# A change to a kernel

A Trainium2 kernel in Tile. Each change is traced through the code before it is run; then its result is given, and at the end why.

## The inputs

From the reference program:

~~~python
D_MODEL = 2048
BATCH = 1
SEQ = 512
DEPTH = 1
GRID_W = 64
CTX_LEN = 256
D_HGRN = 1024
HGRN_HEADS = 8
HGRN_HEAD_DIM = D_HGRN // HGRN_HEADS
CHUNK = 64
D_POOL = 512
POOL_WINDOWS = (2, 4, 8, 16)
POOL_GROUP = D_POOL // len(POOL_WINDOWS)
D_CONV = 512
D_FF = 5632
D_IN = 5 * D_HGRN + D_POOL + 3 * D_CONV
ALPHA = (2 * DEPTH) ** 0.25
BETA = (8 * DEPTH) ** -0.25
EPS = 1e-6
F_MIN = 1e-30
F32 = jnp.float32
kernel_name = 'hybrid_hgrn2_pool_shortconv_dit'
_first_inputs = setup_inputs
_narrow_inputs = setup_inputs
_drawn_inputs = setup_inputs
def setup_inputs(seed: int = 0):
    key = jax.random.key(seed)
    ks = iter(jax.random.split(key, 24))
    def nrm(shape, s):
        return s * jax.random.normal(next(ks), shape, F32)
    D = D_MODEL
    return {
        'x': nrm((BATCH, SEQ, D), 1.0),
        'c': nrm((BATCH, D), 1.0),
        'ctx': nrm((BATCH, CTX_LEN, D), 1.0),
        'c_ctx': nrm((D,), 1.0),
        'w_ada': nrm((DEPTH, D, 6 * D), 0.5 * D ** -0.5),
        'b_ada': nrm((DEPTH, 6 * D), 0.01),
        'w_in': nrm((DEPTH, D, D_IN), D ** -0.5),
        'lb_logits': nrm((2, DEPTH, D_HGRN), 0.5),
        'hgrn_norm_w': 1.0 + nrm((DEPTH, D_HGRN), 0.02),
        'pool_w': nrm((DEPTH, len(POOL_WINDOWS), POOL_GROUP, POOL_GROUP), POOL_GROUP ** -0.5),
        'pool_scale': 1.0 + nrm((DEPTH, D_POOL), 0.1),
        'conv_w': nrm((DEPTH, 3, D_CONV), 3 ** -0.5),
        'w_out': nrm((DEPTH, D, D), BETA * D ** -0.5),
        'ln1_g': 1.0 + nrm((DEPTH, D), 0.02),
        'ln1_b': nrm((DEPTH, D), 0.02),
        'w_up': nrm((DEPTH, D, 2 * D_FF), D ** -0.5),
        'ffn_conv_w': nrm((DEPTH, 3, D_FF), 3 ** -0.5),
        'ffn_conv_b': nrm((DEPTH, D_FF), 0.01),
        'w_down': nrm((DEPTH, D_FF, D), BETA * D_FF ** -0.5),
        'ln2_g': 1.0 + nrm((DEPTH, D), 0.02),
        'ln2_b': nrm((DEPTH, D), 0.02),
    }
def setup_inputs(seed=0):
    import zlib
    import numpy as np
    out = dict(_first_inputs(seed))
    spreads = {}
    factors = {'ctx': 29.852,
     'c_ctx': 8.0,
     'b_ada': 8.0,
     'hgrn_norm_w': 167.369,
     'pool_scale': 30.467,
     'ln1_g': 22.132,
     'ln1_b': 21.603,
     'ffn_conv_b': 200.0,
     'ln2_g': 23.742,
     'ln2_b': 24.108,
     'w_up': 3.088,
     'ffn_conv_w': 3.788,
     'w_down': 3.095}
    for name, (base, spread) in spreads.items():
        noise = np.random.default_rng([zlib.crc32(name.encode()), seed]).standard_normal(out[name].shape)
        drawn = base * np.exp(spread * noise) if base else spread * noise
        out[name] = jnp.asarray(drawn.astype(out[name].dtype))
    for name, factor in factors.items():
        out[name] = (out[name] * factor).astype(out[name].dtype)
    return out
def setup_inputs(seed=0):
    out = dict(_narrow_inputs(seed))
    wider = {'hgrn_norm_w': 3.13, 'pool_scale': 3.13, 'conv_w': 6.85, 'ln2_g': 3.21, 'ln2_b': 3.18}
    for name, times in wider.items():
        mean = out[name].mean()
        out[name] = (mean + times * (out[name] - mean)).astype(out[name].dtype)
    return out
def setup_inputs(seed=0):
    import zlib
    import numpy as np
    out = dict(_drawn_inputs(seed))
    spreads = {}
    factors = {}
    for name, (base, spread) in spreads.items():
        noise = np.random.default_rng([zlib.crc32(name.encode()), seed]).standard_normal(out[name].shape)
        drawn = base * np.exp(spread * noise) if base else spread * noise
        out[name] = jnp.asarray(drawn.astype(out[name].dtype))
    for name, factor in factors.items():
        out[name] = (out[name] * factor).astype(out[name].dtype)
    return out
~~~

## The kernel

This version passes the check below. Parts that the changes do not touch are left out, as marked.

~~~python
from contextlib import ExitStack
import numpy as np
import concourse.bass as bass
import concourse.tile as tile
from concourse import mybir
from concourse.masks import make_identity
F32 = mybir.dt.float32
F32R = mybir.dt.float32r
U8 = mybir.dt.uint8
AF = mybir.ActivationFunctionType
ALU = mybir.AluOpType
PSUM = bass.MemoryType.PSUM
P = 128
D = 2048
KT = D // P
L = 512
LC = 256
NTT = L // P
H = 8
DH = 1024
DFF = 5632
NFF = DFF // P
ALPHA = 2.0 ** 0.25
EPS = 1e-6
F_MIN = 1e-30
LEVELS = (1, 2, 4, 8, 16, 32, 64)
POOL_WINDOWS = (2, 4, 8, 16)
ADA_BLOCKS = (1, 1, 2, 4, 4, 4)
K_BLOCKS = (1, 1, 2, 4, 4, 4)
AHEAD = 600
SPLIT_PAIRS = 3
PORTIONS = (14, 14, 12, 4)
def vw(ap, dims, off=0):
    return bass.AP(tensor=ap.tensor, offset=ap.offset + off,
                   ap=[list(ap.ap[0])] + [list(d) for d in dims])
# ... lines 36 to 55 left out
class Kernel:
    def __init__(self, ctx, tc, I, out):
        self.tc, self.nc, self.I, self.out = tc, tc.nc, I, out
        self.ctx = ctx
        self.persist = ctx.enter_context(tc.tile_pool(name="persist", bufs=1))
        self.ps = ctx.enter_context(tc.tile_pool(name="ps", bufs=1, space=PSUM))
        self.ahead = 0
    def mmbank(self, name, dt=F32):
        return self.ps.tile([P, 512], dt, name=name, tag="mm", bufs=5)
    def glbank(self, name):
        return self.ps.tile([P, 512], F32, name=name, tag="gl", bufs=3)
    def a2(self, name, dt=F32R, n=512):
        return self.persist.tile([P, n], dt, name=name, tag="a2", bufs=34)
    def wload(self, name, src, n, cols, split=True, lo_engine=None):
        nc = self.nc
        with self.tc.high_priority(offset=self.ahead):
            raw = self.persist.tile([P, n, cols], F32, name=f"wr_{name}", tag="wr", bufs=3)
            nc.sync.dma_start(out=raw, in_=src.rearrange("(k p) c -> p k c", p=P))
            if not split:
                return raw
            hi = self.persist.tile([P, n, cols], F32R, name=f"wh_{name}", tag="wh", bufs=2)
            lo = self.persist.tile([P, n, cols], F32R, name=f"wl_{name}", tag="wl", bufs=2)
            nc.scalar.copy(out=hi, in_=raw)
            (lo_engine or nc.vector).tensor_tensor(out=lo, in0=raw, in1=hi.bitcast(F32), op=ALU.subtract)
        return hi, lo
    def mm3(self, out, st, mv, start, stop):
        mm = self.nc.tensor.matmul
        mm(out=out, lhsT=st[0], rhs=mv[0], start=start, stop=False)
        mm(out=out, lhsT=st[0], rhs=mv[1], start=False, stop=False)
        mm(out=out, lhsT=st[1], rhs=mv[0], start=False, stop=stop)
    def rstd(self, pool, var_ap, name, tag, n=1, scale=None):
        nc = self.nc
        t = pool.tile([P, n], F32, name=f"{name}_e", tag=f"{tag}_e", bufs=2)
        if scale is None:
            nc.vector.tensor_scalar(out=t, in0=var_ap, scalar1=EPS, scalar2=None, op0=ALU.add)
        else:
            nc.vector.tensor_scalar(out=t, in0=var_ap, scalar1=scale, scalar2=EPS,
                                    op0=ALU.mult, op1=ALU.add)
        r = pool.tile([P, n], F32, name=f"{name}_r", tag=f"{tag}_r", bufs=2)
        nc.gpsimd.tensor_tensor(out=r, in0=t, in1=self.mhalf[:, 0:n], op=ALU.pow)
        return r
    def affine(self, y, mv, r, g, b):
        nc = self.nc
        nc.vector.scalar_tensor_tensor(out=y, in0=y, scalar=mv[:, 0:1], in1=g, op0=ALU.subtract, op1=ALU.mult)
        nc.vector.scalar_tensor_tensor(out=y, in0=y, scalar=r, in1=b, op0=ALU.mult, op1=ALU.add)
    def setup(self):
        nc, I, pp = self.nc, self.I, self.persist
        self.ident = pp.tile([P, P], F32, name="ident")
        make_identity(nc, self.ident)
        self.ones = pp.tile([P, 32], F32, name="ones")
        nc.vector.memset(self.ones, 1.0)
        self.ones_r = pp.tile([P, P], F32R, name="ones_r")
        nc.scalar.copy(out=self.ones_r, in_=vw(self.ones[:, :], [[0, 4], [1, 32]]))
        self.mhalf = pp.tile([P, 4], F32, name="mhalf")
        nc.vector.memset(self.mhalf, -0.5)
        self.zero = pp.tile([P, 1], F32, name="zero")
        nc.vector.memset(self.zero, 0.0)
        self.cols = {}
    def columns(self, pool, parts, name):
        nc = self.nc
        n = sum(a.shape[0] for _, a in parts)
        rows = pool.tile([n, P], F32, name=f"rows_{name}", tag="rows", bufs=1)
        o = 0
        for _, a in parts:
# ... lines 120 to 123 left out
        col = self.persist.tile([P, n], F32, name=f"col_{name}")
# ... lines 125 to 129 left out
    def setup_columns1(self, pool):
        nc, I, pp = self.nc, self.I, self.persist
# ... lines 132 to 137 left out
        sg = pool.tile([P, 2 * KT], F32, name="sg_c")
        nc.scalar.activation(out=sg, in_=cc, func=AF.Sigmoid)
        self.csil = pp.tile([P, 2 * KT], F32, name="csil")
        nc.vector.tensor_tensor(out=self.csil, in0=cc, in1=sg, op=ALU.mult)
        self.cpad = pool.tile([P, KT, 32], F32, name="cpad")
# ... lines 143 to 145 left out
    def setup_columns2(self, pool):
        nc, I, pp = self.nc, self.I, self.persist
        f = lambda a: a.rearrange("(n p) -> n p", p=P)
        self.sel = pp.tile([P, 8], F32, name="sel")
        nc.sync.dma_start(out=self.sel, in_=I["k_sel"])
        self.columns(pool, [("b_ada", f(I["b_ada"][0])),
                            ("lb", I["lb_logits"].rearrange("a b (n p) -> (a b n) p", p=P)),
                            ("norm_w", f(I["hgrn_norm_w"][0])),
                            ("pool_scale", f(I["pool_scale"][0]))], "a")
    def setup_columns3(self, pool):
        nc, I, pp = self.nc, self.I, self.persist
        f = lambda a: a.rearrange("(n p) -> n p", p=P)
        self.masks = pp.tile([P, 7, P], U8, name="masks")
        mf = pool.tile([P, 7, P], F32, name="masks_f", tag="xn", bufs=2)
# ... lines 160 to 164 left out
        e = pp.tile([P, 2 * H], F32, name="lb_e")
        mx = pool.tile([P, 2 * H], F32, name="lb_mx")
# ... lines 167 to 169 left out
        s = pool.tile([P, 2 * H], F32, name="lb_s")
        nc.vector.tensor_copy(out=s, in_=e)
        nc.vector.reciprocal(out=s, in_=s)
        pr = pool.tile([P, 2 * H], F32, name="lb_p")
        nc.vector.tensor_tensor(out=pr, in0=e, in1=s, op=ALU.mult)
        self.lb = pp.tile([P, 2 * H], F32, name="lb_lo")
        nc.vector.tensor_tensor(out=self.lb, in0=pr, in1=pr, op=ALU.subtract)
        self.oml = pp.tile([P, 2 * H], F32, name="lb_oml")
        nc.vector.tensor_scalar(out=self.oml, in0=self.lb, scalar1=-1.0, scalar2=1.0,
                                op0=ALU.mult, op1=ALU.add)
    def norm_in(self, src, tiles, rp, name):
        nc = self.nc
        for t, chunks in enumerate(tiles):
            st = rp.tile([P, 4, 6], F32, name=f"st_{name}{t}", tag="st", bufs=2)
            for q, xs in enumerate(chunks):
                nc.vector.bn_stats(out=st[:, q], in_=xs)
            mv = rp.tile([P, 2], F32, name=f"mv_{name}{t}", tag="mv", bufs=2)
            nc.vector.bn_aggr(out=mv, in_=st)
            r = self.rstd(rp, mv[:, 1:2], f"ln_{name}{t}", "ln")
            nmr = rp.tile([P, 1], F32, name=f"nmr_{name}{t}", tag="nmr", bufs=2)
# ... lines 190 to 196 left out
    def load_in(self, xp, rp):
        nc = self.nc
        last = xp.tile([P, NTT, 512], F32, name="x_last", tag="s0", bufs=1)
        self.xn = []
        for t in range(NTT):
            chunks = []
            for j in range(4):
                c = self.a2(f"xn_{t}_{j}", F32) if j < 3 else last[:, t]
                nc.sync.dma_start(out=c, in_=self.I["x"][0, t * P:(t + 1) * P, 512 * j:512 * j + 512])
                chunks.append(c)
            self.xn.append(chunks)
    def load_ctx(self, rp):
        nc = self.nc
        self.cn = []
        for t in range(LC // P):
            chunks = []
            for j in range(4):
                c = (self.a2(f"cn_{t}_{j}", F32) if j < 2 else
                     rp.tile([P, 512], F32, name=f"cn_{t}_{j}", tag="hc", bufs=18))
                nc.sync.dma_start(out=c, in_=self.I["ctx"][0, t * P:(t + 1) * P, 512 * j:512 * j + 512])
                chunks.append(c)
            self.cn.append(chunks)
    def ada_first(self, rp, k0, n):
# ... lines 220 to 223 left out
        for q in range(KT // kp):
            pieces = []
            for s in range(2):
                if n == 1:
                    raw = self.a2(f"ada_{k0}_{q}_{s}", F32).rearrange("p (k c) -> p k c", k=kp)
                else:
                    pool, tag = ((self.xp, "k"), (rp, "xn"))[s]
                    raw = pool.tile([P, kp, nf], F32, name=f"ada_{k0}_{q}_{s}", tag=tag, bufs=2)
# ... lines 232 to 240 left out
        sb = rp.tile([P, nf], F32, name=f"adas_{k0}", tag="adas", bufs=1)
# ... lines 242 to 253 left out
    def modulate1(self, xp, rp, k0, n):
        nc = self.nc
        m = lambda k, i: self.mods1[:, 4 * k + i:4 * k + i + 1]
        tmp = xp.tile([P, n, L], F32, name=f"tx_{k0}", tag="v", bufs=2)
# ... lines 258 to 269 left out
        tmp = rp.tile([P, n, LC], F32, name=f"tc_{k0}", tag="tc", bufs=1)
# ... lines 271 to 278 left out
        h = rp.tile([P, n, LC], F32R, name=f"hch_{k0}", tag="hc", bufs=18)
        l = rp.tile([P, n, LC], F32R, name=f"hcl_{k0}", tag="hc", bufs=18)
        nc.scalar.copy(out=h, in_=tmp)
        nc.gpsimd.tensor_tensor(out=l, in0=tmp, in1=h.bitcast(F32), op=ALU.subtract)
        for e in range(n):
            self.hch.append(h[:, e])
            self.hcl.append(l[:, e])
    def proj_T(self, banks, wt, kts, hi, lo, first, last, shared=False):
        wh, wl = wt
        for j, k in enumerate(kts):
            for h in range(2):
                self.mm3(banks[h], (wh[:, j, h * P:(h + 1) * P], wl[:, j, h * P:(h + 1) * P]),
                         (hi[k], lo[k]),
                         start=(first and j == 0 and (h == 0 or not shared)),
                         stop=(last and j == len(kts) - 1 and (h == 1 or not shared)))
    def proj_N(self, banks, wt, kts, hi, lo, ntt, first, last):
        wh, wl = wt
        for j, k in enumerate(kts):
            for t in range(ntt):
                tk = slice(t * P, (t + 1) * P)
                self.mm3(banks[t // 2][:, (t % 2) * 256:(t % 2) * 256 + 256],
                         (hi[k][:, tk], lo[k][:, tk]), (wh[:, j, :], wl[:, j, :]),
                         start=(first and j == 0 and t % 2 == 0),
                         stop=(last and j == len(kts) - 1 and t % 2 == 1))
    def ramp(self, xp, rp):
        nc, w = self.nc, self.I["w_in"][0]
        self.mods1 = rp.tile([P, KT * 4], F32, name="mods1")
# ... lines 306 to 310 left out
        T0 = [xp.tile([P, 2, L], F32, name=f"T_{h}", tag="t", bufs=2) for h in range(2)]
        V0 = xp.tile([P, NTT, 256], F32, name="v_0", tag="v", bufs=2)
        accC = [[rp.tile([P, 512], F32, name=f"accC_{d}_{p}") for p in range(4)] for d in range(2)]
        accV = [rp.tile([P, 512], F32, name=f"accV_{p}") for p in range(4)]
        def put(dst, src, first):
            if first:
                nc.scalar.copy(out=dst, in_=src)
            else:
                nc.vector.tensor_tensor(out=dst, in0=src, in1=dst, op=ALU.add)
# ... lines 320 to 322 left out
        def advance(k_end):
            while ada and ada[0][0] < k_end:
                b = ada.pop(0)
                if b[0] > 0:
                    self.ada_first(rp, *b)
                for k in range(b[0], b[0] + b[1], 2):
                    self.modulate1(xp, rp, k, min(2, b[1]))
        k0 = 0
        for kb, nk in enumerate(K_BLOCKS):
# ... lines 332 to 338 left out
            for ty in range(3):
                for p in range(4):
                    c0 = DH * (1 + ty) + 256 * p
                    wt = self.wload(f"r_{kb}_{ty}_{p}", w[k0 * P:(k0 + nk) * P, c0:c0 + 256], nk, 256)
                    if ty == 0:
                        if p == 0:
                            b = [self.mmbank(f"rv_{kb}_{i}") for i in range(2)]
                            self.proj_N(b, wt, kts, self.hxh, self.hxl, NTT, True, True)
                            for i in range(2):
                                put(V0[:, 2 * i:2 * i + 2].rearrange("p a b -> p (a b)"), b[i], first)
                        b = self.mmbank(f"rcv_{kb}_{p}")
                        self.proj_N([b], wt, kts, self.hch, self.hcl, LC // P, True, True)
                        put(accV[p], b, first)
                    else:
                        d = ty - 1
                        if p == 0:
                            b = [self.mmbank(f"rx_{kb}_{d}_{i}") for i in range(2)]
                            self.proj_T(b, wt, kts, self.hxh, self.hxl, True, True)
                            for i in range(2):
                                put(T0[i][:, 1 - d], b[i], first)
                        b = self.mmbank(f"rc_{kb}_{d}_{p}")
                        self.proj_T([b[:, 0:LC], b[:, LC:512]], wt, kts, self.hch, self.hcl, True, True, shared=True)
                        put(accC[d][p], b, first)
            k0 += nk
        self.S0 = xp.tile([P, 2, H, P], F32, name="S0", tag="s0", bufs=1)
        for p in range(4):
            kc = [None, None]
            for d in range(2):
                z = accC[d][p]
                kp = rp.tile([P, 2, 512], F32, name=f"ckp_{d}_{p}", tag="xn", bufs=2)
# ... lines 369 to 371 left out
                for h in range(2):
# ... lines 373 to 376 left out
                    if d == 0:
# ... lines 378 to 381 left out
                        nc.vector.tensor_tensor(out=ks, in0=ks, in1=pr[:, h * LC + 1:(h + 1) * LC], op=ALU.mult)
                    else:
                        nc.vector.tensor_tensor_scan(
                            out=pr[:, h * LC:h * LC + LC - 1], data0=z[:, h * LC:h * LC + LC - 1],
# ... lines 386 to 389 left out
                for i in range(4):
                    nc.tensor.transpose(out=pt[:, i * P:(i + 1) * P], in_=k[:, i * P:(i + 1) * P], identity=self.ident)
                nc.scalar.copy(out=z, in_=pt)
                pst = self.glbank(f"cst_{d}_{p}")
                for h in range(2):
                    for i in range(2):
                        nc.tensor.matmul(out=pst[:, h * P:(h + 1) * P], lhsT=z[:, (2 * h + i) * P:(2 * h + i + 1) * P],
                                         rhs=accV[p][:, i * 256 + h * P:i * 256 + (h + 1) * P],
                                         start=(i == 0), stop=(i == 1))
                nc.scalar.copy(out=self.S0[:, d, 2 * p:2 * p + 2].rearrange("p a b -> p (a b)"), in_=pst[:, 0:256])
        return T0, V0
    def gate_f(self, s, col):
        nc = self.nc
        nc.vector.tensor_scalar(out=s, in0=s, scalar1=self.oml[:, col:col + 1], scalar2=self.lb[:, col:col + 1],
                                op0=ALU.mult, op1=ALU.add)
        nc.vector.tensor_scalar(out=s, in0=s, scalar1=F_MIN, scalar2=None, op0=ALU.max)
    def gate_k(self, s, col):
        self.nc.scalar.activation(out=s, in_=s, func=AF.Copy, scale=self.oml[:, col:col + 1])
    def gates(self, zsrc, T, K, d, col):
        nc = self.nc
        nc.scalar.activation(out=K[:, d], in_=zsrc, func=AF.Sigmoid, scale=-1.0)
        nc.scalar.activation(out=T[:, 1 - d], in_=zsrc, func=AF.Sigmoid)
        self.gate_f(T[:, 1 - d], col)
        self.gate_k(K[:, d], col)
    def proj_x(self, name, c0, natural=False):
        w = self.I["w_in"][0]
        b = [self.mmbank(f"px_{name}_{i}") for i in range(2)]
        for q in range(4):
            wt = self.wload(f"x_{name}_{q}", w[512 * q:512 * q + 512, c0:c0 + 256], 4, 256)
            self.background()
            kts = list(range(4 * q, 4 * q + 4))
            if natural:
                self.proj_N(b, wt, kts, self.hxh, self.hxl, NTT, q == 0, q == 3)
            else:
                self.proj_T(b, wt, kts, self.hxh, self.hxl, q == 0, q == 3)
        return b
    def heads(self, xp, gp, T0, V0):
        nc = self.nc
        for p in range(4):
            qs, Qs, gs = [], [], []
            b = self.proj_x(f"q{p}", 256 * p)
            for h in range(2):
                sg = gp.tile([P, L], F32, name=f"sq_{p}_{h}", tag="sig", bufs=1)
                nc.scalar.activation(out=sg, in_=b[h], func=AF.Sigmoid)
                q = gp.tile([P, L], F32, name=f"q_{p}_{h}", tag="q", bufs=2)
                nc.vector.tensor_tensor(out=q, in0=b[h], in1=sg, op=ALU.mult)
                qs.append(q)
            if p == 0:
                T, V = T0, V0
            else:
                V = xp.tile([P, NTT, 256], F32, name=f"v_{p}", tag="v", bufs=2)
                b = self.proj_x(f"v{p}", DH + 256 * p, natural=True)
                for i in range(2):
                    nc.scalar.copy(out=V[:, 2 * i:2 * i + 2].rearrange("p a b -> p (a b)"), in_=b[i])
            b = self.proj_x(f"g{p}", 4 * DH + 256 * p)
            for h in range(2):
                g = gp.tile([P, L], F32, name=f"g_{p}_{h}", tag="gs", bufs=2)
                nc.scalar.activation(out=g, in_=b[h], func=AF.Sigmoid)
                nc.vector.tensor_tensor(out=g, in0=b[h], in1=g, op=ALU.mult)
                gs.append(g)
            if p > 0:
                T = [xp.tile([P, 2, L], F32, name=f"T_{2 * p + h}", tag="t", bufs=2) for h in range(2)]
            K = [xp.tile([P, 2, L], F32, name=f"K_{2 * p + h}", tag="k", bufs=2) for h in range(2)]
# ... lines 453 to 458 left out
            for h in range(2):
                Q = gp.tile([P, 2, L], F32, name=f"Q_{p}_{h}", tag="Q", bufs=2)
                nc.vector.tensor_tensor(out=Q, in0=vw(qs[h][:, :], [[0, 2], [1, L]]), in1=T[h], op=ALU.mult)
                Qs.append(Q)
            steps = [self.gla(gp, 2 * p + h, qs[h], Qs[h], K[h], T[h], V[:, :, h * P:(h + 1) * P], gs[h])
                     for h in range(2)]
# ... lines 465 to 469 left out
    def gla(self, gp, hd, q, Q, K, T, V, gs):
        nc = self.nc
        A = gp.tile([P, L], F32, name=f"A_{hd}", tag="A", bufs=2)
        A3 = A.rearrange("p (c t) -> p c t", c=4)
        Qa, Ka = Q[:, :, :], K[:, :, :]
        T2 = gp.tile([P, 2, L // 2], F32, name=f"T2_{hd}", tag="T2", bufs=2)
        cur, ts_, oth, tso = T[:, :, :], L, T2[:, :, :], L // 2
        n = L
        for li, m in enumerate(LEVELS):
            nb = L // (2 * m)
            kc = gp.tile([P, L], F32, name=f"kc_{hd}_{m}", tag="kc", bufs=2)
# ... lines 481 to 483 left out
            for c in range(4):
                nc.tensor.matmul(out=pl[:, c * P:(c + 1) * P], lhsT=kc[:, c * P:(c + 1) * P],
                                 rhs=vw(Qa, [[2 * m, 64 // m], [L + m, 2], [1, m]], c * P), start=True, stop=True)
            if li == 0:
                nc.scalar.copy(out=A, in_=pl)
                kd = gp.tile([P, L], F32, name=f"kd_{hd}", tag="kc", bufs=2)
                nc.gpsimd.tensor_tensor(out=kd, in0=K[:, 0], in1=K[:, 1], op=ALU.add)
                pd = self.glbank(f"dg_{hd}")
                for c in range(4):
                    nc.tensor.matmul(out=pd[:, c * P:(c + 1) * P], lhsT=kd[:, c * P:(c + 1) * P],
                                     rhs=q[:, c * P:(c + 1) * P], start=True, stop=True)
                self.put_masked(A3, pd, 0)
            else:
                self.put_masked(A3, pl, li)
            qv = vw(Qa, [[2 * m, nb], [L + m, 2], [1, m]])
            nc.vector.tensor_tensor(out=qv, in0=qv, in1=vw(cur, [[2, nb], [ts_ - 1, 2], [0, m]], 1), op=ALU.mult)
            kf = vw(Ka, [[2 * m, nb], [1, m]])
            kb = vw(Ka, [[2 * m, nb], [1, m]], L + m)
            nc.gpsimd.tensor_tensor(out=kf, in0=kf, in1=vw(cur, [[2, nb], [0, m]], ts_ + 1), op=ALU.mult)
            nc.gpsimd.tensor_tensor(out=kb, in0=kb, in1=vw(cur, [[2, nb], [0, m]]), op=ALU.mult)
            nc.vector.tensor_tensor(out=vw(oth, [[tso, 2], [1, nb]]), in0=vw(cur, [[ts_, 2], [2, nb]]),
                                    in1=vw(cur, [[ts_, 2], [2, nb]], 1), op=ALU.mult)
            cur, ts_, oth, tso = oth, tso, cur, ts_
            yield
        kT = gp.tile([P, 2, 3, P], F32, name=f"kT_{hd}", tag="kT", bufs=1)
        S = gp.tile([P, 2, 3, P], F32, name=f"S_{hd}", tag="S", bufs=1)
        states = [[None] * 4, [None] * 4]
        for d in range(2):
            pk = self.glbank(f"kTp_{hd}_{d}")
            for i in range(3):
                nc.tensor.transpose(out=pk[:, i * P:(i + 1) * P], in_=K[:, d, (i + d) * P:(i + d + 1) * P],
                                    identity=self.ident)
            nc.scalar.copy(out=kT[:, d].rearrange("p a b -> p (a b)"), in_=pk[:, 0:3 * P])
            pu = self.glbank(f"U_{hd}_{d}")
            for i in range(3):
                nc.tensor.matmul(out=pu[:, i * P:(i + 1) * P], lhsT=kT[:, d, i], rhs=V[:, i + d], start=True, stop=True)
            order = (0, 1, 2) if d == 0 else (2, 1, 0)
            prev = self.S0[:, d, hd]
            states[d][0 if d == 0 else 3] = prev
            for i in order:
                c = i + d
                nc.vector.scalar_tensor_tensor(out=S[:, d, i], in0=prev, scalar=vw(cur, [[1, 1]], (1 - d) * ts_ + c),
                                               in1=pu[:, i * P:(i + 1) * P], op0=ALU.mult, op1=ALU.add)
                prev = S[:, d, i]
                states[d][c + 1 if d == 0 else c - 1] = prev
        po = self.glbank(f"o_{hd}")
        for c in range(4):
            tk = slice(c * P, (c + 1) * P)
            nc.tensor.matmul(out=po[:, tk], lhsT=A[:, tk], rhs=V[:, c], start=True, stop=False)
            nc.tensor.matmul(out=po[:, tk], lhsT=Q[:, 1, tk], rhs=states[0][c], start=False, stop=False)
            nc.tensor.matmul(out=po[:, tk], lhsT=Q[:, 0, tk], rhs=states[1][c], start=False, stop=True)
        ss = gp.tile([P, 4], F32, name=f"ss_{hd}", tag="ss", bufs=2)
        sq = gp.tile([P, P], F32, name=f"sqr_{hd}", tag="sqr", bufs=1)
# ... lines 537 to 539 left out
        on = gp.tile([P, L], F32, name=f"on_{hd}", tag="sig", bufs=1)
        for c in range(4):
            nc.vector.tensor_scalar(out=on[:, c * P:(c + 1) * P], in0=po[:, c * P:(c + 1) * P],
                                    scalar1=r[:, c:c + 1], scalar2=None, op0=ALU.mult)
        pt = self.glbank(f"oT_{hd}")
        for c in range(4):
            nc.tensor.transpose(out=pt[:, c * P:(c + 1) * P], in_=on[:, c * P:(c + 1) * P], identity=self.ident)
        o = gp.tile([P, L], F32, name=f"ot_{hd}", tag="o", bufs=16)
        nc.vector.scalar_tensor_tensor(out=o, in0=pt, scalar=self.cols["norm_w"][:, hd:hd + 1], in1=gs,
                                       op0=ALU.mult, op1=ALU.mult)
        self.o[hd] = o
    def put_masked(self, A3, pl, i):
        self.nc.vector.copy_predicated(out=A3, mask=vw(self.masks[:, i], [[0, 4], [1, P]]),
                                       data=pl.rearrange("p (c t) -> p c t", c=4))
    def background(self):
        self.bg_due += 2.8
        while self.bg_due >= 1.0:
            self.bg_due -= 1.0
            next(self.bg, None)
    def ada_rest(self, gp):
        nc, w = self.nc, self.I["w_ada"][0]
        for g in range(16):
            acc = gp.tile([P, 512], F32, name=f"aacc_{g}", tag="aacc", bufs=1)
            c0 = 2 * D + 512 * g
            for k in range(KT):
                raw = gp.tile([P, 512], F32, name=f"a2_{g}_{k}", tag="wa", bufs=2)
                nc.sync.dma_start(out=raw, in_=w[k * P:(k + 1) * P, c0:c0 + 512])
                if k == 0:
                    nc.vector.tensor_scalar(out=acc, in0=raw, scalar1=self.csil[:, 0:1], scalar2=None, op0=ALU.mult)
                else:
                    nc.vector.scalar_tensor_tensor(out=acc, in0=raw, scalar=self.csil[:, k:k + 1], in1=acc,
                                                   op0=ALU.mult, op1=ALU.add)
                if k < KT - 1:
                    yield
            pr = self.glbank(f"a2r_{g}")
            for i in range(4):
                nc.tensor.matmul(out=pr[32 * i:32 * i + 32, 0:P], lhsT=self.ones,
                                 rhs=acc[:, i * P:(i + 1) * P], start=True, stop=True)
            rs = gp.tile([P, P], F32, name=f"a2s_{g}", tag="sqr", bufs=1)
            nc.scalar.copy(out=rs, in_=pr[:, 0:P])
            pc = self.glbank(f"a2c_{g}")
            nc.tensor.matmul(out=pc[:, 0:4], lhsT=rs, rhs=self.sel[:, 4:8], start=True, stop=True)
            dst = self.mods2[:, 4 * g:4 * g + 4]
            bc = self.cols["b_ada"][:, 2 * KT + 4 * g:2 * KT + 4 * g + 4]
            if g // 4 == 2:
                nc.vector.scalar_tensor_tensor(out=dst, in0=pc[:, 0:4], scalar=1.0, in1=bc, op0=ALU.add, op1=ALU.add)
            else:
                nc.vector.tensor_tensor(out=dst, in0=pc[:, 0:4], in1=bc, op=ALU.add)
            yield
    def row_chunk(self, pool, name, base, j, tag, scratch):
        nc = self.nc
        dg = scratch(f"dg_{name}_{j}")
        for i in range(4):
            nc.vector.tensor_scalar(out=dg[:, i * P:(i + 1) * P], in0=self.ident,
                                    scalar1=self.mods2[:, base + 4 * j + i:base + 4 * j + i + 1], scalar2=None,
                                    op0=ALU.mult)
        dh, dl = self.a2(f"dh_{name}_{j}"), self.a2(f"dl_{name}_{j}")
        nc.scalar.copy(out=dh, in_=dg)
        nc.vector.tensor_tensor(out=dl, in0=dg, in1=dh.bitcast(F32), op=ALU.subtract)
        pb = self.glbank(f"row_{name}_{j}")
        nc.tensor.matmul(out=pb, lhsT=self.ones_r, rhs=dh, start=True, stop=False)
        nc.tensor.matmul(out=pb, lhsT=self.ones_r, rhs=dl, start=False, stop=True)
        t = pool.tile([P, 512], F32, name=f"rowt_{name}_{j}", tag=tag[0], bufs=tag[1])
        nc.scalar.copy(out=t, in_=pb)
        return t
    def local(self, gp):
        nc, I = self.nc, self.I
        pw = gp.tile([P, 4, P], F32, name="pool_w", tag="q", bufs=2)
        nc.sync.dma_start(out=pw, in_=I["pool_w"][0].rearrange("g p q -> p g q"))
        inv = gp.tile([P, 4, 64], F32, name="inv", tag="sig", bufs=1)
        nc.sync.dma_start(out=inv, in_=I["k_inv"])
        R = L // 64
        for p in range(2):
            b = self.proj_x(f"pool{p}", 5 * DH + 256 * p)
            for i in range(2):
                g = 2 * p + i
                win = POOL_WINDOWS[g]
                W = 64 + win
                pad = gp.tile([P, R, W], F32, name=f"pad_{g}", tag="Q", bufs=2)
                nc.gpsimd.memset(pad, 0.0)
                nc.vector.tensor_copy(out=pad[:, :, win // 2:win // 2 + 64],
                                      in_=b[i].rearrange("p (r t) -> p r t", t=64))
                src, s = pad, 1
                tmp = gp.tile([P, R, W], F32, name=f"win_{g}", tag="Q", bufs=2)
# ... lines 624 to 631 left out
                dd = gp.tile([P, R, 64], F32, name=f"pd_{g}", tag="gs", bufs=2)
                nc.vector.tensor_tensor(out=dd, in0=sums[:, :, 0:64], in1=vw(inv[:, g], [[0, R], [1, 64]]), op=ALU.mult)
                nc.vector.tensor_tensor(out=dd, in0=dd, in1=pad[:, :, win // 2:win // 2 + 64], op=ALU.subtract)
                py = self.glbank(f"py_{g}")
                nc.tensor.matmul(out=py, lhsT=pw[:, g], rhs=dd.rearrange("p r t -> p (r t)"), start=True, stop=True)
                o = gp.tile([P, L], F32, name=f"op_{g}", tag="o", bufs=16)
                nc.scalar.activation(out=o, in_=py, func=AF.Copy, scale=self.cols["pool_scale"][:, g:g + 1])
                self.o[H + g] = o
        cw = self.cols["conv_w"]
        base = 5 * DH + 512
        for p in range(2):
            b = self.proj_x(f"cg{p}", base + 512 + 256 * p)
            cg = []
            for i in range(2):
                t = gp.tile([P, L], F32, name=f"cg_{p}_{i}", tag="A", bufs=2)
                nc.scalar.copy(out=t, in_=b[i])
                cg.append(t)
            b = self.proj_x(f"ch{p}", base + 1024 + 256 * p)
            ys = []
            for i in range(2):
                n = 2 * p + i
                nc.vector.tensor_tensor(out=cg[i], in0=b[i], in1=cg[i], op=ALU.mult)
                y = gp.tile([P, L], F32, name=f"cy_{p}_{i}", tag="o", bufs=16)
# ... lines 655 to 659 left out
                nc.vector.scalar_tensor_tensor(out=y3[:, :, 0:63], in0=c3[:, :, 1:64], scalar=cw[:, 8 + n:9 + n],
                                               in1=y3[:, :, 0:63], op0=ALU.mult, op1=ALU.add)
                ys.append(y)
            b = self.proj_x(f"cb{p}", base + 256 * p)
            for i in range(2):
                nc.vector.tensor_tensor(out=ys[i], in0=b[i], in1=ys[i], op=ALU.mult)
                self.o[H + 4 + 2 * p + i] = ys[i]
    def split_o(self):
        nc = self.nc
        self.oh, self.ol = [], []
        for k in range(KT):
            h, l = self.a2(f"oh_{k}"), self.a2(f"ol_{k}")
            nc.scalar.copy(out=h, in_=self.o[k])
            nc.vector.tensor_tensor(out=l, in0=self.o[k], in1=h.bitcast(F32), op=ALU.subtract)
            self.oh.append(h)
            self.ol.append(l)
    def out_half(self, cp, hf):
        nc, w = self.nc, self.I["w_out"][0]
        x = self.I["x"][0]
        tts = (2 * hf, 2 * hf + 1)
        stats = {}
        for t in tts:
            self.y[t] = cp.tile([P, 4, 512], F32, name=f"y_{t}", tag="y", bufs=4)
            nc.sync.dma_start(out=self.y[t], in_=x[t * P:(t + 1) * P].rearrange("p (c j) -> p c j", j=512))
            stats[t] = cp.tile([P, 4, 6], F32, name=f"st1_{t}", tag="st", bufs=4)
        for j in range(4):
            g1 = self.row_chunk(cp, f"g1_{hf}", 0, j, ("rb", 1), lambda n: cp.tile([P, 512], F32, name=n, tag="rc", bufs=2))
            b = [self.mmbank(f"wo_{hf}_{j}_{i}") for i in range(2)]
            for q in range(8):
                wt = self.wload(f"wo_{hf}_{j}_{q}", w[256 * q:256 * q + 256, 512 * j:512 * j + 512], 2, 512)
                for jj in range(2):
                    k = 2 * q + jj
                    for i, t in enumerate(tts):
                        tk = slice(t * P, (t + 1) * P)
                        self.mm3(b[i], (self.oh[k][:, tk], self.ol[k][:, tk]), (wt[0][:, jj], wt[1][:, jj]),
                                 start=(k == 0), stop=(k == KT - 1))
            for i, t in enumerate(tts):
                tmp = cp.tile([P, 512], F32, name=f"wt_{hf}_{j}_{i}", tag="rc", bufs=2)
                nc.vector.tensor_tensor(out=tmp, in0=b[i], in1=g1, op=ALU.mult)
                yc = self.y[t][:, j]
                nc.vector.scalar_tensor_tensor(out=yc, in0=yc, scalar=ALPHA, in1=tmp, op0=ALU.mult, op1=ALU.add)
                nc.vector.bn_stats(out=stats[t][:, j], in_=yc)
        return stats
    def norm_mid(self, cp, hf, stats):
        nc, I = self.nc, self.I
        tts = (2 * hf, 2 * hf + 1)
        mvs, st2 = {}, {}
        for t in tts:
            mv = cp.tile([P, 2], F32, name=f"mv1_{t}", tag="mv", bufs=4)
            nc.vector.bn_aggr(out=mv, in_=stats[t])
            mvs[t] = (mv, self.rstd(cp, mv[:, 1:2], f"ln1_{t}", "ln"))
            st2[t] = cp.tile([P, 4, 6], F32, name=f"st2_{t}", tag="st", bufs=4)
        for j in range(4):
            rows = []
            for nm in ("ln1_g", "ln1_b"):
                rt = cp.tile([P, 512], F32, name=f"{nm}_{hf}_{j}", tag="ra", bufs=2)
                src = I[nm][0:1, 512 * j:512 * j + 512]
                nc.sync.dma_start(out=rt, in_=src.broadcast_to((P, 512)))
                rows.append(rt)
            for t in tts:
                yc = self.y[t][:, j]
# ... lines 721 to 723 left out
        for t in tts:
            mv = cp.tile([P, 2], F32, name=f"mv2_{t}", tag="mv", bufs=4)
            nc.vector.bn_aggr(out=mv, in_=st2[t])
            mvs[t] = (mv, self.rstd(cp, mv[:, 1:2], f"ln2_{t}", "ln"))
        for j in range(4):
            xns = []
            for t in tts:
                mv, r = mvs[t]
                xn = cp.tile([P, 512], F32, name=f"xn2_{t}_{j}", tag="rc", bufs=2)
                nc.vector.tensor_scalar(out=xn, in0=self.y[t][:, j], scalar1=mv[:, 0:1], scalar2=r,
                                        op0=ALU.subtract, op1=ALU.mult)
                xns.append(xn)
            for kk in range(2):
                pt = self.glbank(f"x2T_{hf}_{j}_{kk}")
                for e in range(2):
                    for i in range(2):
                        nc.tensor.transpose(out=pt[:, e * 256 + i * P:e * 256 + (i + 1) * P],
                                            in_=xns[i][:, (2 * kk + e) * P:(2 * kk + e + 1) * P], identity=self.ident)
                k2 = 2 * j + kk
                tmp = self.a2(f"m2_{hf}_{k2}", F32)
                for e in range(2):
                    k = 2 * k2 + e
                    nc.scalar.activation(out=tmp[:, e * 256:(e + 1) * 256], in_=pt[:, e * 256:(e + 1) * 256],
                                         func=AF.Identity, scale=self.mods2[:, 2 * KT + k:2 * KT + k + 1],
                                         bias=self.mods2[:, KT + k:KT + k + 1])
                if hf == 0:
                    self.h2h.append(cp.tile([P, 2, L], F32R, name=f"h2h_{k2}", tag="hx2", bufs=16))
                    self.h2l.append(cp.tile([P, 2, L], F32R, name=f"h2l_{k2}", tag="hx2", bufs=16))
                tk = slice(hf * 256, hf * 256 + 256)
                t3 = tmp.rearrange("p (e t) -> p e t", e=2)
                hh = self.h2h[k2][:, :, tk]
                nc.scalar.copy(out=hh, in_=t3)
                nc.vector.tensor_tensor(out=self.h2l[k2][:, :, tk], in0=t3, in1=hh.bitcast(F32), op=ALU.subtract)
    def up(self, p, t0, n):
        nc, w = self.nc, self.I["w_up"][0]
        tags = ("mm", "mm", "mm", "gl") if self.upc % 2 == 0 else ("mm", "mm", "gl", "gl")
        self.upc += 1
        nb = {"mm": 5, "gl": 3}
        banks = [self.ps.tile([P, 512], F32, name=f"up_{p}_{t0}_{i}", tag=tags[i], bufs=nb[tags[i]]) for i in range(4)]
        tk = slice(t0, t0 + n)
        for s in (1, 0):
            for q in range(4):
                wh, wl = self.wload(f"up_{p}_{t0}_{s}_{q}",
                                    w[512 * q:512 * q + 512, s * DFF + 256 * p:s * DFF + 256 * p + 256], 4, 256)
                for j in range(4):
                    k = 4 * q + j
                    mv = (self.h2h[k // 2][:, k % 2, tk], self.h2l[k // 2][:, k % 2, tk])
                    for i in range(2):
                        self.mm3(banks[2 * s + i][:, 0:n], (wh[:, j, i * P:(i + 1) * P], wl[:, j, i * P:(i + 1) * P]),
                                 mv, start=(k == 0), stop=(k == KT - 1))
        for i in range(2):
            f = 2 * p + i
            u, g = banks[i][:, 0:n], banks[2 + i][:, 0:n]
            c = self.a2(f"cv_{f}_{t0}", F32)[:, 0:n]
            s = self.a2(f"cs_{f}_{t0}", F32)[:, 0:n]
            col = lambda nm: self.cols[nm][:, f:f + 1]
            nc.scalar.activation(out=c, in_=g, func=AF.Identity, scale=col("ffn_w1"), bias=col("ffn_b"))
            g3 = g.rearrange("p (r t) -> p r t", t=64)
            c3 = c.rearrange("p (r t) -> p r t", t=64)
            nc.vector.scalar_tensor_tensor(out=c3[:, :, 1:64], in0=g3[:, :, 0:63], scalar=col("ffn_w0"),
                                           in1=c3[:, :, 1:64], op0=ALU.mult, op1=ALU.add)
            nc.vector.scalar_tensor_tensor(out=c3[:, :, 0:63], in0=g3[:, :, 1:64], scalar=col("ffn_w2"),
                                           in1=c3[:, :, 0:63], op0=ALU.mult, op1=ALU.add)
            nc.scalar.activation(out=s, in_=c, func=AF.Sigmoid)
            nc.gpsimd.tensor_tensor(out=s, in0=c, in1=s, op=ALU.mult)
            nc.vector.tensor_tensor(out=c, in0=u, in1=s, op=ALU.mult)
            if f not in self.h:
                self.h[f] = (self.a2(f"hh_{f}"), self.a2(f"hl_{f}"))
            hh, hl = self.h[f][0][:, tk], self.h[f][1][:, tk]
            nc.scalar.copy(out=hh, in_=c)
            nc.gpsimd.tensor_tensor(out=hl, in0=c, in1=hh.bitcast(F32), op=ALU.subtract)
    def acc_y(self, cp, t, j, bank, first, adder=None):
        nc = self.nc
        tmp = self.a2(f"yt_{t}_{j}", F32)
        nc.vector.tensor_tensor(out=tmp, in0=bank, in1=self.g2[j], op=ALU.mult)
        yc = self.y[t][:, j]
        if first:
            nc.vector.scalar_tensor_tensor(out=yc, in0=yc, scalar=ALPHA, in1=tmp, op0=ALU.mult, op1=ALU.add)
        else:
            (adder or nc.vector).tensor_tensor(out=yc, in0=yc, in1=tmp, op=ALU.add)
    def down(self, cp, f0, n, first):
        w = self.I["w_down"][0]
        for j in range(4):
            tags = ("mm", "mm", "mm", "gl") if self.upc % 2 == 0 else ("mm", "mm", "gl", "gl")
            self.upc += 1
            nb = {"mm": 5, "gl": 3}
            banks = [self.ps.tile([P, 512], F32, name=f"dn_{f0}_{j}_{i}", tag=tags[i], bufs=nb[tags[i]]) for i in range(4)]
            for q in range(n // 2):
                r0 = (f0 + 2 * q) * P
                wt = self.wload(f"dn_{f0}_{j}_{q}", w[r0:r0 + 256, 512 * j:512 * j + 512], 2, 512)
                for jj in range(2):
                    f = f0 + 2 * q + jj
                    for t in range(NTT):
                        tk = slice(t * P, (t + 1) * P)
                        self.mm3(banks[t], (self.h[f][0][:, tk], self.h[f][1][:, tk]), (wt[0][:, jj], wt[1][:, jj]),
                                 start=(f == f0), stop=(f == f0 + n - 1))
            for t in range(NTT):
                self.acc_y(cp, t, j, banks[t], first)
    def resident(self, cp, f0, n):
        nc, w = self.nc, self.I["w_down"][0]
        self.res = {}
        for f in range(f0, f0 + n):
            for j2 in range(2):
                raw = self.wload(f"rs_{f}_{j2}", w[f * P:(f + 1) * P, 1024 * j2:1024 * j2 + 1024], 1, 1024, split=False)
                for e in range(2):
                    j = 2 * j2 + e
                    t = cp.tile([P, 2, 512], F32R, name=f"res_{f}_{j}", tag="hx2", bufs=16)
                    rv = raw[:, 0, e * 512:(e + 1) * 512]
                    nc.scalar.copy(out=t[:, 0], in_=rv)
                    nc.vector.tensor_tensor(out=t[:, 1], in0=rv, in1=t[:, 0].bitcast(F32), op=ALU.subtract)
                    self.res[f, j] = t
    def finish(self, cp, f0, n):
        nc, I = self.nc, self.I
        rows = {}
        for nm in ("ln2_g", "ln2_b"):
            for j in range(4):
                rt = self.a2(f"{nm}_{j}", F32)
                nc.vector.tensor_copy(out=rt[0:1, 0:1], in_=self.h[NFF - 1][1][0:1, 0:1].bitcast(F32))
                nc.sync.dma_start(out=rt, in_=I[nm][0:1, 512 * j:512 * j + 512].broadcast_to((P, 512)))
                rows[nm, j] = rt
        for t in range(NTT):
            tk = slice(t * P, (t + 1) * P)
            st = cp.tile([P, 4, 6], F32, name=f"st3_{t}", tag="st", bufs=4)
            for j in range(4):
                bank = self.mmbank(f"fin_{t}_{j}")
                for f in range(f0, f0 + n):
                    r = self.res[f, j]
                    self.mm3(bank, (self.h[f][0][:, tk], self.h[f][1][:, tk]), (r[:, 0], r[:, 1]),
                             start=(f == f0), stop=(f == f0 + n - 1))
                self.acc_y(cp, t, j, bank, False, nc.gpsimd if j < 2 else None)
                nc.vector.bn_stats(out=st[:, j], in_=self.y[t][:, j])
            mv = cp.tile([P, 2], F32, name=f"mv3_{t}", tag="mv", bufs=4)
            nc.vector.bn_aggr(out=mv, in_=st)
            r = self.rstd(cp, mv[:, 1:2], f"ln3_{t}", "ln")
            nmr = cp.tile([P, 1], F32, name=f"nmr_{t}", tag="nmr", bufs=2)
            nc.vector.tensor_scalar(out=nmr, in0=mv[:, 0:1], scalar1=r, scalar2=-1.0, op0=ALU.mult, op1=ALU.mult)
            pooled = (3, 2) if t < NTT - 1 else (3,)
            for j in (3, 0, 2, 1):
                yc = self.y[t][:, j]
                if j in pooled:
                    nc.scalar.activation(out=yc, in_=yc, func=AF.Identity, scale=r, bias=nmr)
                    nc.gpsimd.tensor_tensor(out=yc, in0=yc, in1=rows["ln2_g", j], op=ALU.mult)
                    nc.gpsimd.tensor_tensor(out=yc, in0=yc, in1=rows["ln2_b", j], op=ALU.add)
                else:
                    self.affine(yc, mv, r, rows["ln2_g", j], rows["ln2_b", j])
                nc.sync.dma_start(out=self.out[0, t * P:(t + 1) * P, 512 * j:512 * j + 512], in_=yc)
    def run(self):
        tc, nc = self.tc, self.nc
        self.setup()
        self.mods2 = self.persist.tile([P, 4 * KT], F32, name="mods2")
        self.o = [None] * KT
        with tc.tile_pool(name="xp", bufs=1) as xp:
            self.xp = xp
            with tc.tile_pool(name="rp", bufs=1) as rp:
# ... lines 878 to 881 left out
            with tc.tile_pool(name="gp", bufs=1) as gp:
# ... lines 883 to 888 left out
        with tc.tile_pool(name="cp", bufs=1) as cp:
            self.y, self.h2h, self.h2l, self.h = {}, [], [], {}
            self.upc = 0
            st0 = self.out_half(cp, 0)
            self.norm_mid(cp, 0, st0)
            st1 = self.out_half(cp, 1)
            for p in range(SPLIT_PAIRS):
                self.up(p, 0, 256)
            self.norm_mid(cp, 1, st1)
            for p in range(SPLIT_PAIRS):
                self.up(p, 256, 256)
            f0 = 0
            bounds = []
            for n in PORTIONS:
                bounds.append((f0, n))
                f0 += n
            pair = SPLIT_PAIRS
            for i, (f0, n) in enumerate(bounds[:-1]):
                end = bounds[-1][0] + bounds[-1][1] if i == len(bounds) - 2 else f0 + n
                while 2 * pair < end:
                    self.up(pair, 0, L)
                    pair += 1
                if i == 0:
                    g2tags = (("ra", 2), ("ra", 2), ("rb", 1), ("rc", 2))
                    self.g2 = [self.row_chunk(cp, "g2", 3 * KT, j, g2tags[j],
                                              lambda n_: self.a2(n_, F32))
                               for j in range(4)]
                self.down(cp, f0, n, i == 0)
            self.resident(cp, *bounds[-1])
            self.finish(cp, *bounds[-1])
_INS = ['x', 'c', 'ctx', 'c_ctx', 'w_ada', 'b_ada', 'w_in', 'lb_logits', 'hgrn_norm_w', 'pool_w',
        'pool_scale', 'conv_w', 'w_out', 'ln1_g', 'ln1_b', 'w_up', 'ffn_conv_w', 'ffn_conv_b',
        'w_down', 'ln2_g', 'ln2_b']
def build(tc, aps, out):
    with ExitStack() as ctx:
        Kernel(ctx, tc, aps, out).run()
def kernel(**inputs):
    import concourse.bacc as bacc
    from concourse.bass_utils import run_bass_kernel_spmd
    nc = bacc.Bacc("TRN2", target_bir_lowering=False, num_devices=1)
    arrays, aps = {}, {}
    host = {n: np.ascontiguousarray(inputs[n]) for n in _INS}
    host.update(host_constants())
    for name, a in host.items():
        arrays[f"in_{name}_dram"] = a
        aps[name] = nc.dram_tensor(f"in_{name}_dram", a.shape, mybir.dt.from_np(a.dtype), kind="ExternalInput").ap()
    out = nc.dram_tensor("out_0_dram", (1, L, D), F32, kind="ExternalOutput").ap()
    with tile.TileContext(nc) as tc:
        build(tc, aps, out)
    r = run_bass_kernel_spmd(nc, [arrays], core_ids=[0])
    return r.results[0]["out_0_dram"]
~~~

## The check

Each version is built for the chip and then run in the instruction-level simulator with its race detector on. The run must end, and the outputs must be finite and agree with the reference within bounds. A version can fail by a data race, a semaphore race, a deadlock, NaN or inf, wrong values, a read of memory that it has not written, or a refusal by the build. The simulator fills memory that was never written with NaN and refuses most reads of bytes that still belong to an earlier tile. Tile gives a tile its slot at its first write; tiles of one tag take their slots in the order in which the code first writes them, while other ready work may be reordered; a deadlock over slots is found when the kernel is built. The race detector takes semaphore waits and drains, with what follows from them, as order. Queue order serves between TensorE's matmuls and transposes, except in the row-tile case below; on another engine it does not order a compute instruction's write after an earlier compute instruction's read, whatever the distance. It also counts as data races, when nothing orders them, two engines on one PSUM bank and 32-partition quadrant, reads included; two matmuls from different row tiles of one tiling mode into one bank and quadrant; and two Pool instructions in which different Q7 cores both read or both write the same 16 partitions, the cores being counted from each operand's start partition. A wait on an engine's compute instruction covers its earlier compute instructions. Most reads of SBUF or PSUM bytes last written under another tensor's name are refused, padding included.

## Change 1, to the kernel above

~~~diff
--- before.py
+++ after.py
@@ -586,19 +586,23 @@
             else:
                 nc.vector.tensor_tensor(out=dst, in0=pc[:, 0:4], in1=bc, op=ALU.add)
             yield
-    def row_chunk(self, pool, name, base, j, tag, scratch):
-        nc = self.nc
-        dg = scratch(f"dg_{name}_{j}")
+    def row_prepare(self, name, base, j, dg=None):
+        nc = self.nc
+        if dg is None:
+            dg = self.a2(f"dg_{name}_{j}", F32)
+        dh, dl = self.a2(f"dh_{name}_{j}"), self.a2(f"dl_{name}_{j}")
         for i in range(4):
             nc.vector.tensor_scalar(out=dg[:, i * P:(i + 1) * P], in0=self.ident,
                                     scalar1=self.mods2[:, base + 4 * j + i:base + 4 * j + i + 1], scalar2=None,
                                     op0=ALU.mult)
-        dh, dl = self.a2(f"dh_{name}_{j}"), self.a2(f"dl_{name}_{j}")
         nc.scalar.copy(out=dh, in_=dg)
         nc.vector.tensor_tensor(out=dl, in0=dg, in1=dh.bitcast(F32), op=ALU.subtract)
+        return dh, dl
+    def row_chunk(self, pool, name, j, parts, tag):
+        nc = self.nc
         pb = self.glbank(f"row_{name}_{j}")
-        nc.tensor.matmul(out=pb, lhsT=self.ones_r, rhs=dh, start=True, stop=False)
-        nc.tensor.matmul(out=pb, lhsT=self.ones_r, rhs=dl, start=False, stop=True)
+        nc.tensor.matmul(out=pb, lhsT=self.ones_r, rhs=parts[0], start=True, stop=False)
+        nc.tensor.matmul(out=pb, lhsT=self.ones_r, rhs=parts[1], start=False, stop=True)
         t = pool.tile([P, 512], F32, name=f"rowt_{name}_{j}", tag=tag[0], bufs=tag[1])
         nc.scalar.copy(out=t, in_=pb)
         return t
@@ -683,9 +687,11 @@
             nc.sync.dma_start(out=self.y[t], in_=x[t * P:(t + 1) * P].rearrange("p (c j) -> p c j", j=512))
             stats[t] = cp.tile([P, 4, 6], F32, name=f"st1_{t}", tag="st", bufs=4)
         for j in range(4):
-            g1 = self.row_chunk(cp, f"g1_{hf}", 0, j, ("rb", 1), lambda n: cp.tile([P, 512], F32, name=n, tag="rc", bufs=2))
             b = [self.mmbank(f"wo_{hf}_{j}_{i}") for i in range(2)]
             for q in range(8):
+                if q == 4:
+                    parts = self.row_prepare(f"g1_{hf}", 0, j,
+                                             cp.tile([P, 512], F32, name=f"dg_{hf}_{j}", tag="rc", bufs=2))
                 wt = self.wload(f"wo_{hf}_{j}_{q}", w[256 * q:256 * q + 256, 512 * j:512 * j + 512], 2, 512)
                 for jj in range(2):
                     k = 2 * q + jj
@@ -693,6 +699,7 @@
                         tk = slice(t * P, (t + 1) * P)
                         self.mm3(b[i], (self.oh[k][:, tk], self.ol[k][:, tk]), (wt[0][:, jj], wt[1][:, jj]),
                                  start=(k == 0), stop=(k == KT - 1))
+            g1 = self.row_chunk(cp, f"g1_{hf}", j, parts, ("rb", 1))
             for i, t in enumerate(tts):
                 tmp = cp.tile([P, 512], F32, name=f"wt_{hf}_{j}_{i}", tag="rc", bufs=2)
                 nc.vector.tensor_tensor(out=tmp, in0=b[i], in1=g1, op=ALU.mult)
@@ -850,7 +857,7 @@
                     r = self.res[f, j]
                     self.mm3(bank, (self.h[f][0][:, tk], self.h[f][1][:, tk]), (r[:, 0], r[:, 1]),
                              start=(f == f0), stop=(f == f0 + n - 1))
-                self.acc_y(cp, t, j, bank, False, nc.gpsimd if j < 2 else None)
+                self.acc_y(cp, t, j, bank, False, nc.gpsimd if j < 2 and t < NTT - 1 else None)
                 nc.vector.bn_stats(out=st[:, j], in_=self.y[t][:, j])
             mv = cp.tile([P, 2], F32, name=f"mv3_{t}", tag="mv", bufs=4)
             nc.vector.bn_aggr(out=mv, in_=st)
@@ -903,16 +910,17 @@
                 bounds.append((f0, n))
                 f0 += n
             pair = SPLIT_PAIRS
+            self.g2 = []
+            g2tags = (("ra", 2), ("ra", 2), ("rb", 1), ("rc", 2))
             for i, (f0, n) in enumerate(bounds[:-1]):
                 end = bounds[-1][0] + bounds[-1][1] if i == len(bounds) - 2 else f0 + n
                 while 2 * pair < end:
+                    parts = self.row_prepare("g2", 3 * KT, len(self.g2)) if len(self.g2) < 4 else None
                     self.up(pair, 0, L)
+                    if parts:
+                        j = len(self.g2)
+                        self.g2.append(self.row_chunk(cp, "g2", j, parts, g2tags[j]))
                     pair += 1
-                if i == 0:
-                    g2tags = (("ra", 2), ("ra", 2), ("rb", 1), ("rc", 2))
-                    self.g2 = [self.row_chunk(cp, "g2", 3 * KT, j, g2tags[j],
-                                              lambda n_: self.a2(n_, F32))
-                               for j in range(4)]
                 self.down(cp, f0, n, i == 0)
             self.resident(cp, *bounds[-1])
             self.finish(cp, *bounds[-1])
~~~

### Trace

1. The hunks in order.
   - `row_chunk` is split. `row_prepare` makes dg, dh, dl (dg from the caller or from tag a2; dh and dl from a2, 34 slots). `row_chunk` keeps the two matmuls into a gl bank and the copy into an SBUF row.
   - `out_half`: the g1 row was made before the matmuls. Now `row_prepare` runs at q == 4, with dg in tag rc (2 slots), and `row_chunk` runs after q = 7 (tag rb, 1 slot).
   - `finish`: the adder is gpsimd only for j < 2 and t < 3.
   - `run`: the g2 rows are made one per `up` call instead of four before the first `down`; tags a2, gl, ra, rb, rc.

2. Are dh and dl complete before the matmuls read them? In `row_prepare`, the loop i = 0..3 writes dg columns 0-127, 128-255, 256-383 and 384-511. Then `nc.scalar.copy(out=dh, in_=dg)` and `tensor_tensor(out=dl, ...)` write all 512 columns of each. The returned pair is `parts[0]`, `parts[1]`, used as `rhs` with `ones_r`. Operand dtypes (F32R by F32R into F32 PSUM) and the start/stop flags are those of the removed lines. Every tile is a Tile tile, so its RAW edges are generated. Closed by the full-width writes.

3. Could moving the a2() calls for dh and dl above the dg write upset tag order? Slots are taken at the first write. First writes run dg, dh, dl in both forms, and all three start at partition 0. The call order does not matter. Closed.

4. Column indices. For g1 the base is 0, so j = 0 reads mods2 columns 0..3 and j = 3 reads 12..15. For g2 the base is 48, so j = 0 reads 48..51 and j = 3 reads 60..63. `mods2` is [P, 64]. `j` for g2 is `len(self.g2)` both at preparation and at `row_chunk`, and the append happens only after the latter's value is fixed, so both see the same j.

5. Slots of a2 in `out_half`. `split_o` holds 16 × 2 = 32 tiles through `out_half(cp, 1)`, leaving 2.
   - At hf = 0, j = 0, q = 4: dg sits in rc, so a2 needs only dh and dl, total 34. They are held until the two row matmuls after q = 7.
   - Does anything between ask for a2? The printed lines there are `wload` (tags wr, wh, wl) and `mm3`, so nothing does.
   - j = 1 gets the two slots when j = 0's row matmuls end, and those depend only on dh, dl, `ones_r` and a gl bank.
   - After j = 3 of hf = 0, `norm_mid` takes m2_0_0 .. m2_0_7, each freed after its split. dh_1_0 follows in tag order.
   - After `out_half(1)` the 32 tiles are freed, before the c tile of `up(0, 0, 256)` has need of more.
   No cycle follows: each row's dh and dl fit in the 2 slots that oh and ol leave, and its row matmuls free them again.

6. Tag rc, 2 slots: dg_0_0, wt_0_0_0, wt_0_0_1, dg_0_1 and so on. dg_0_0 ends with the dl subtraction. wt_0_0_0 can use the other slot, and wt_0_0_1 takes dg's slot. dg_0_1 at q = 4 of j = 1 needs wt_0_0_0 read by the `scalar_tensor_tensor` into yc, which depends only on b of j = 0, g1 of j = 0 and the loaded yc. After j = 3 the xn2 tiles follow; their transposes need gl banks and m2 tiles, free by step 5. Closed with no wait pointing backwards.

7. Tag rb and the banks. The row tile of j = 1 waits for both tmp multiplies of j = 0, which read b[0], b[1] and g1 of j = 0. b is now held until the row exists: 2 of 5 mm banks, so j = 1 can take 2 others and j = 2 waits for j = 0's release. The row's gl bank is a separate physical bank among 3. While it is filled, no other group shares its bank, so its first_mm clears only its own bits, within the whole-bank zero region the Trainium skill's PSUM page gives.

8. Does g2 have four entries before `down` reads `self.g2[j]`? bounds are (0,14), (14,14), (28,12), (40,4). At i = 0, end = 14 and pair starts at 3: pairs 3, 4, 5, 6 satisfy 2·pair < 14 and pair 7 does not. That is four `up` calls and four rows. At i = 1, pair 7: length 4, so parts is None and `if parts:` is false. A two-tuple is truthy. Closed by the count.

9. a2 in this loop, worst trip of those that make a g2 row, pair 6. `up(6)` adds c, s, hh, hl for f = 12 (30), then c, s, hh, hl for f = 13: at most 34 even if nothing is freed meanwhile. If dg were still held the count would be 35, but dg frees after the dl subtraction, which waits on nothing in `up`. First trip, pair 3: 12 held plus 3, far below. After `row_chunk`, 28 are held, and `down` uses yt tiles in the remaining 6.

10. gl banks: upc is 6 at pair 3, so its tags are three mm and one gl; pair 4 uses two gl. Order is up3's bank, row 0, then up4's banks[2] and banks[3]. Row 0 and two for up4 fill three, so up4's second waits on up3's bank, freed by up3's own elementwise reads. Those need c, s from a2, shown free. Row 0's release needs only the copy into ra.

11. g2 destinations: ra, ra, rb, rc. The last ra users are ln1 rows of `norm_mid(1)`, rb's is g1_1_3, and rc's are xn2 tiles, all read before or without the new rows. Two ra slots hold g2[0] and g2[1], rb and rc one each, and no printed line writes those tags afterwards. The rows survive to `finish`.

12. `finish`: for t = 3, j = 0 and 1, the adder is None, so `(adder or nc.vector)` adds SBUF yc and SBUF tmp, both from partition 0: a legal operand pair, same arithmetic. `bn_stats` reads yc next on the same engine. The Trainium skill's VectorE page warns that DRAIN does not make same-engine read-after-write safe; Tile's tracked RAW edge supplies the wait, as j = 2, 3 already require.

13. Names: `dg_{hf}_{j}` gives dg_0_0, distinct from gla's dg_0. Lines of `run` are partly left out, so a further caller of `row_chunk` cannot be excluded from there; the printed calls all match the new signature.

14. Weighing: no fault was found. The riskiest access is the longer hold of dh and dl with 34 of 34 a2 slots taken in `out_half`. It is closed by the matmul loop between them taking no a2 tile. The forecast is a pass.

Verdict before the run: it passes the check (chance of passing: 93 in 100).

### Result

The version passed the check.

## Why change 1 passed

A near version deadlocked:

~~~text
DeadlockException: Deadlock detected!
Tile dl_g1_0_0_9215 (needed by I-9221, InstTensorTensor from kernel.py::597) is waiting for a slot of tag 'a2' of pool 'persist' (bufs=34); all of that tag's slots are held by dg_g1_0_0_9213, dh_g1_0_0_9214, oh_0_9138, oh_10_9178, oh_11_9182, oh_12_9186, oh_13_9190, oh_14_9194, oh_15_9198, oh_1_9142, oh_2_9146, oh_3_9150, oh_4_9154, oh_5_9158, oh_6_9162, oh_7_9166, oh_8_9170, oh_9_9174, ol_0_9139, ol_10_9179, ol_11_9183, ol_12_9187, ol_13_9191, ol_14_9195, ol_15_9199, ol_1_9143, ol_2_9147, ol_3_9151, ol_4_9155, ol_5_9159, ol_6_9163, ol_7_9167, ol_8_9171, ol_9_9175.
[cut]
~~~

From that version to this one:

~~~diff
--- before.py
+++ after.py
@@ -587,7 +587,9 @@
                 nc.vector.tensor_tensor(out=dst, in0=pc[:, 0:4], in1=bc, op=ALU.add)
             yield
-    def row_prepare(self, name, base, j):
-        nc = self.nc
-        dg, dh, dl = self.a2(f"dg_{name}_{j}", F32), self.a2(f"dh_{name}_{j}"), self.a2(f"dl_{name}_{j}")
+    def row_prepare(self, name, base, j, dg=None):
+        nc = self.nc
+        if dg is None:
+            dg = self.a2(f"dg_{name}_{j}", F32)
+        dh, dl = self.a2(f"dh_{name}_{j}"), self.a2(f"dl_{name}_{j}")
         for i in range(4):
             nc.vector.tensor_scalar(out=dg[:, i * P:(i + 1) * P], in0=self.ident,
@@ -686,7 +688,9 @@
             stats[t] = cp.tile([P, 4, 6], F32, name=f"st1_{t}", tag="st", bufs=4)
         for j in range(4):
-            parts = self.row_prepare(f"g1_{hf}", 0, j)
             b = [self.mmbank(f"wo_{hf}_{j}_{i}") for i in range(2)]
             for q in range(8):
+                if q == 4:
+                    parts = self.row_prepare(f"g1_{hf}", 0, j,
+                                             cp.tile([P, 512], F32, name=f"dg_{hf}_{j}", tag="rc", bufs=2))
                 wt = self.wload(f"wo_{hf}_{j}_{q}", w[256 * q:256 * q + 256, 512 * j:512 * j + 512], 2, 512)
                 for jj in range(2):
~~~

The tight place is tag a2 in `out_half`. `split_o` fills 16 `oh` and 16 `ol` tiles, which the `mm3` calls still read for both halves, so 2 of the 34 slots remain.

In the near version, `row_prepare` took `dg`, `dh` and `dl` all from a2, which makes 35. The message lists exactly `dg_g1_0_0`, `dh_g1_0_0` and the 32 `oh`/`ol` tiles as holders, with `dl_g1_0_0` waiting. `dg` cannot go first, because the subtraction that writes `dl` reads it. The `oh`/`ol` tiles cannot go either: later matmuls need them, and row 0 needs `dl`.

The passing version hands in `cp.tile([P, 512], F32, name=f"dg_{hf}_{j}", tag="rc", bufs=2)`. Only `dh` and `dl` then draw on a2: 34 of 34. Both are read by the row matmuls after q = 7, and no printed line in between takes an a2 tile, so the next j finds 2 slots. The old code did the same through its `scratch` lambda.

The `if q == 4` placement is likely not needed against this fault; that variant was not run. For g2, `dg` stays in a2 and fits: 24 held at pair 6 plus 3 is 27, then at most 34 once `dg` is gone. The deciding rule, one slot per live tile of a tag, comes from the code's `bufs=34` and the message.

On a chip. No chip run of this version is shown, and a pass in the simulator leaves that open.

The trace in hindsight. The forecast was right. Step 5 decided it: 32 tiles held, `dg` in rc, `dh` and `dl` making 34. The near version's 35th tile confirms that count for a2 in `out_half`.

Step 10 miscounts in "Row 0 and two for up4 fill three": the up3 bank is also held, so it is up3, row 0 and up4's first that fill three. Its next clause, that up4's second waits on up3's bank, need not hold: row 0's bank may be freed first, by the copy into ra; either way nothing changes.

The recounts in steps 8 and 9 hold: four `up` calls for pairs 3 to 6, 24 held, 34 at most. The pass settles the doubts of steps 6, 7 and 11 about building without a slot cycle. Step 13 left open unseen callers in `run`; the pass settles that too.

To carry over. When a helper that makes scratch tiles is split or moved, count its live tiles in the shared tag at each call site, scratch included, against the tiles held there; a caller with fewer slots free than that count can take its scratch from another tag.
